# Two transformer layers: three attention branches, gated merge and product-key experts

A Trainium2 kernel in raw Bass, and a series of changes to it. Each change is traced through the code, then its result is given.

The kernel runs two layers in a loop on every engine, with SP streaming weight chunks through the four slots of `raw`. ACT writes the high part of each chunk into `w_hi`, DVE writes the remainder of most of them into `w_lo`, and `product` on PE is three matmuls. Most intermediate data are views of one `arena` tensor whose words are reused from phase to phase. In the softmax phase DVE writes masked scores into `sring`, ACT exponentiates them, DVE normalises them and PE transposes them. Counting semaphores such as `w_ready`, `hi_ready`, `smax_ready` and `probT_mm` are what order the engines.

## The inputs

The reference program's inputs, by name, type and shape:

~~~text
x: float32 [1, 256, 1024]
norm1_g: float32 [2, 1024]
w_in: float32 [2, 1024, 7680]
a_qnorm_g: float32 [2, 64]
a_knorm_g: float32 [2, 64]
lam_q1: float32 [2, 64]
lam_k1: float32 [2, 64]
lam_q2: float32 [2, 64]
lam_k2: float32 [2, 64]
a_subln_g: float32 [2, 128]
b_qnorm_g: float32 [2, 64]
b_knorm_g: float32 [2, 64]
b_rel_bias: float32 [2, 8, 257]
w_branch: float32 [2, 3, 512, 1024]
w_out: float32 [2, 1024, 1024]
norm2_g: float32 [2, 1024]
peer_wq: float32 [2, 1024, 2048]
peer_subkeys: float32 [2, 2, 8, 128, 128]
peer_u: float32 [2, 16384, 1024]
peer_v: float32 [2, 16384, 1024]
~~~

## The kernel

This version passes the check below. Parts that the changes do not touch are left out, as marked.

~~~python
import math
from contextlib import ExitStack
import numpy as np
import concourse.bass as bass
from concourse import mybir
D, T, LAYERS = 1024, 256, 2
P = 128
TT = T // P
KC = D // P
HD = 64
A_HEADS, B_HEADS, C_HEADS = 4, 8, 8
PEER_HEADS, KEYS, TOPK = 8, 128, 16
REL = 128
SLOTS, SLOT = 4, 1024
N_QKV, N_GATE, N_BR, N_OUT, N_WQ = 36, 24, 12, 8, 16
N_STREAM = N_QKV + N_GATE + N_BR + N_OUT + N_WQ
PAIRS = KEYS // 2
EARLY = 18
LATE = PAIRS - EARLY
N_EARLY = 2 * EARLY
N_LAYER = N_STREAM + 4 * PAIRS
N_DVE = N_LAYER - N_EARLY
N_V = N_STREAM + 4 * LATE
ROUNDS = N_LAYER // SLOTS
N_USED = 27 + 12 + 6 + 8
UP_ORDER = (2, 1, 0)
GROUP = 8
EPS = 1e-6
SCALE = HD ** -0.5
NEG = -1e30
C_N1, C_N2, C_SUB, C_LAMI, C_OML, C_COS, C_SIN = 0, 8, 16, 17, 18, 19, 35
C_GAIN, C_LAM = 51, 307
N_PAR = 563
TOK, VV, QKT, GATE, YT, MRG, BIAS, SCR = 0, 6144, 9216, 15360, 21504, 24576, 26624, 28672
ROPE, LAMW, PAR, MASKS = MRG, MRG + 256, SCR + 3072, SCR + 3072 + 608
SRING, PTR, YSQ, YAN, UPT = 0, 2048, 3072, 4096, 5120
PQT, SSB, CAND, EQ, TOPV, TOPI, TOPF, BV, BP, PAB, PABF, BEST_D = (
    0, 4096, 9216, 11264, 13312, 13824, 14336, 14848, 15104, 15360, 15872, 16384)
EQ2 = 16896
class Signal:
    def __init__(self, sem, per_layer, start=0):
        self.sem, self.per_layer, self.start = sem, per_layer, start
    def at(self, layer, n):
        return layer * self.per_layer + (self.start + n)
class Count:
    def __init__(self):
        self.n = 0
    def one(self, ins):
        self.n += 1
def build(nc, x_in, stream, w_u, w_v, subk, params, bias_in, out):
    F = mybir.dt.float32
    FR = mybir.dt.float32r
    U32 = mybir.dt.uint32
    BF = mybir.dt.bfloat16
    ALU = mybir.AluOpType
    ACT = mybir.ActivationFunctionType
    AX = mybir.AxisListType
    ctx = ExitStack()
    with ctx:
        def sb(name, shape, dt=F):
            return ctx.enter_context(nc.sbuf_tensor(name, shape, dt))
        def sem(name):
            return ctx.enter_context(nc.semaphore(name))
        def overlay(*tensors):
            with ExitStack() as region:
                return [region.enter_context(nc.sbuf_tensor(n, shape, dt)) for n, shape, dt in tensors]
        ident = sb("ident", [P, P])
        iota = sb("iota", [P, P])
        blockmask = sb("blockmask", [P, 2 * P])
# ... lines 70 to 90 left out
        g_part_b = sb("g_part_b", [P, 2 * EARLY, 4])
        hot_w_0, key_of = overlay(("hot_w_0", [P, 3, KEYS, GROUP], BF), ("key_of", [P, KEYS, GROUP], BF))
        hot_w = (hot_w_0, hot_w_1)
        wgt_hi, wgt_lo = overlay(("wgt_hi", [P, 2, 512], FR), ("wgt_lo", [P, 2, 512], FR))
        x = sb("x", [P, TT, D])
        route, g_part_a = overlay(("route", [P, 3, T], F), ("g_part_a", [P, 2 * EARLY, 4], F))
        act_h = sb("act_h", [P, 2, 512])
        _, m_hi, m_lo = overlay(("at_tok", [P, TOK + 8], F), ("m_hi", [P, KC, T], FR), ("m_lo", [P, KC, T], FR))
        _, y_hi, y_lo = overlay(("at_qkt", [P, QKT], F), ("y_hi", [P, 3, 4, T], FR), ("y_lo", [P, 3, 4, T], FR))
        arena = sb("arena", [P, KEYS * T])
        ps = ctx.enter_context(nc.psum_tensor("ps", [P, 8, 512], F))
        def view(off, *shape):
            n = int(np.prod(shape))
            v = arena[:, off:off + n]
            names = "abcd"[:len(shape)]
            if len(shape) == 1:
                return v
            spec = f"p ({' '.join(names)}) -> p {' '.join(names)}"
            return v.rearrange(spec, **dict(zip(names, shape)))
        tok = view(TOK, 6, TT, 512)
        vals = view(VV, 3, TT, 512)
        qkT = view(QKT, 6, 4, T)
        gates = view(GATE, 24, T)
        yT = view(YT, 3, 4, T)
        merged = view(MRG, KC, T)
        xs = view(MRG, TT, D)
        bias = view(BIAS, B_HEADS, T)
        subT = view(BIAS, 16, P)
        sq = view(QKT, 8, 512)
        nsq = view(SCR, TT, D)
        cz = view(SCR, 6, 512)
        ctmp = view(TOK + 4096, 3, 512)
        ce = view(YT, 6, 512)
        sring = view(SRING, 4, 2, 256)
        ptr = view(PTR, 2, 512)
        ysq = view(YSQ, 2, 512)
        yan = view(YAN, 2, 512)
        upt = view(UPT, 2, 512)
        pqT = view(PQT, 16, T)
        scores = view(SSB, TT, 16, P)
        cand = view(CAND, 8, 16, 16)
        eq = view(EQ, 8, 16, 16)
        eq2 = view(EQ2, 8, 16, 16)
        topv = view(TOPV, TT, 16, 16)
        topi = view(TOPI, TT, 16, 16).bitcast(U32)
        topf = view(TOPF, TT, 16, 16)
        bestv = view(BV, TT, 8, 16)
        bestp = view(BP, TT, 8, 16).bitcast(U32)
        pab = view(PAB, 2, 8, 16).bitcast(U32)
        pabf = view(PABF, 2, 8, 16)
        bd = view(BEST_D, TT, 128)
        rt_tok = view(EQ2 + 2048, TT, 3, P)
        G = view(0, KEYS, T)
        htmp = view(TOK, 4, 512)
        par = view(PAR, N_PAR)
        strict, below, ones = (view(MASKS + P * k, P) for k in range(3))
        rope_t = view(ROPE, 2, 8, 16)
        lam_w = view(LAMW, 2, HD)
        nmax, rsum, rinv = (view(MRG + 384 + 32 * k, 16, 2) for k in range(3))
        x_loaded = sem("x_loaded")
        w_loaded = [Signal(sem(f"w_loaded{s}"), ROUNDS * 16) for s in range(SLOTS)]
        hi_ready = Signal(sem("hi_ready"), N_LAYER, SLOTS)
        w_ready = Signal(sem("w_ready"), N_DVE, SLOTS)
        early_ready = Signal(sem("early_ready"), N_EARLY)
        early_mm = Signal(sem("early_mm"), EARLY)
        early_gelu = Signal(sem("early_gelu"), EARLY, 2)
        part_ready = Signal(sem("part_ready"), 64)
# ... lines 158 to 189 left out
        prob_ready = Signal(sem("prob_ready"), 16)
        probT_mm = Signal(sem("probT_mm"), 16)
        probT_ready = Signal(sem("probT_ready"), 16)
        mix_mm = Signal(sem("mix_mm"), 16)
# ... lines 194 to 230 left out
        def proj_bank(m):
            if m >= M_G8:
                return (1, 1, 0, 1)[m - M_G8]
            return m % 8 if m < 18 else (m - 18) % 4
        def gate_m(g):
            return (M_G0, M_G4, M_G8)[g // 4] + g % 4
        def used(n):
            if n < N_QKV:
                cb, k = n // 4, n % 4
                return (proj_mm, 2 * cb + 2) if k == 3 else (w_used, 3 * cb + k + 1)
            n -= N_QKV
            if n < N_GATE:
                return (proj_mm, gate_m(n // 2) + 1) if n % 2 else (w_used, 27 + n // 2 + 1)
# ... lines 244 to 251 left out
        SCORE_BANK = (2, 6)
        GATE_STEPS = (0, 1, 2, 3, 7, 8, 11, 12)
        def by_head(i):
            return (i % 8) // 4, i % 4
        def c_heads(c):
            if c < 2:
                return 1, c, [c + 2 * j for j in range(4)]
            par_, g = (c - 2) % 2, (c - 2) // 2
            return 0, par_, [par_ + 4 * g, par_ + 4 * g + 2]
# ... lines 261 to 264 left out
            def load(layer, n, slot, source, early=False):
                if early:
                    sp.wait_ge(early_ready.sem, early_ready.at(layer, n))
                else:
                    sp.wait_ge(w_ready.sem, w_ready.at(layer, n))
                sp.sem_inc(seen_sp, 1)
                sp.dma_start(raw[:, slot, :], source).then_inc(w_loaded[slot].sem, 16)
# ... lines 272 to 277 left out
                def load_u(j, n, slot, early=False):
                    load(layer, n, slot, w_u[bass.ds(layer * KEYS + j, 1), :, :].rearrange("a p n -> p (a n)"), early)
                def load_v(j, n, slot):
                    load(layer, n, slot, w_v[bass.ds(layer, 1), :, bass.ds(j, 1), :].rearrange(
                        "a p b n -> p (a b n)"))
# ... lines 283 to 307 left out
            def fill(t, value):
                own.one(nc.gpsimd.memset(t, value).then_inc(pool_chain, 1))
# ... lines 310 to 334 left out
                def inverse_root(dst, src, count, wait_for, n, ready):
                    pool.wait_ge(wait_for.sem, wait_for.at(layer, n))
                    pool.sem_inc(seen_pool, 1)
                    own.one(nc.gpsimd.tensor_scalar(dst, src, 1.0 / count, EPS, ALU.mult, ALU.add).then_inc(pool_chain, 1))
                    pool.wait_ge(pool_chain, own.n)
                    nc.gpsimd.tensor_tensor(dst, dst, half_neg[:, 0:dst.shape[-1]], ALU.pow
                                            ).then_inc(ready.sem, 1)
# ... lines 342 to 371 left out
        def _(pe):
# ... lines 373 to 375 left out
            def product(out_, left, right, start, stop, group=False):
                mm(out_, left[0], right[0], start=start, stop=False, skip_group_check=group)
                mm(out_, left[0], right[1], start=False, stop=False, skip_group_check=group)
                return mm(out_, left[1], right[0], start=False, stop=stop, skip_group_check=group)
            pe.wait_ge(constants, 1)
            def transposes(dst, src, count):
                for q in range(count):
                    last = nc.tensor.transpose(dst[:, q * P:(q + 1) * P], src[:, q * P:(q + 1) * P], ident[:])
                return last
            with pe.Fori(0, LAYERS) as layer:
                def norm_transposes(which):
                    for n in range(4):
                        t, half = n // 2, n % 2
                        if half == 0:
                            pe.wait_ge(xs_ready.sem, xs_ready.at(layer, 2 * which + t + 1))
                        transposes(ps[:, n, :], xs[:, t, half * 512:(half + 1) * 512], 4
                                   ).then_inc(normT_mm.sem, 1)
# ... lines 393 to 408 left out
                def by_feature(bank, n0, signal, parts=(0, 1)):
                    for c2 in parts:
                        pe.wait_ge(w_ready.sem, w_ready.at(layer, n0 + c2 + 1))
                        for kc in range(KC):
                            last = product(ps[:, bank, c2 * T:(c2 + 1) * T],
                                           [w[:, (n0 + c2) % SLOTS, kc * P:(kc + 1) * P] for w in (w_hi, w_lo)],
                                           [h[:, kc, :] for h in (hT_hi, hT_lo)], start=(kc == 0), stop=(kc == KC - 1))
                        last.then_inc((w_used if c2 == 0 else signal).sem, 1)
# ... lines 417 to 419 left out
                    def bank_free(t):
                        if 2 * cb + t >= 8:
                            pe.wait_ge(proj_ev.sem, proj_ev.at(layer, 2 * cb + t - 7))
                    by_token((hT_hi, hT_lo), lambda t: proj_bank(2 * cb + t), 4 * cb, proj_mm, bank_free)
                def feature_tile(m, ten, t):
                    transposes(ps[:, proj_bank(m), :], tok[:, ten, t, :], 4).then_inc(proj_mm.sem, 1)
# ... lines 426 to 428 left out
                def gate_tiles(g0):
                    for g in range(g0, g0 + 4):
                        pe.wait_ge(proj_ev.sem, proj_ev.at(layer, gate_m(g) - 3))
                        by_feature(proj_bank(gate_m(g)), N_QKV + 2 * g, proj_mm)
                gate_tiles(0)
                for c in range(6):
# ... lines 435 to 457 left out
                for r in range(8):
                    pe.wait_ge(proj_ev.sem, proj_ev.at(layer, M_ABT + r - 3))
                    pe.wait_ge(qk_normed.sem, qk_normed.at(layer, r + 1))
                    feature_tile(M_ABT + r, r // 2, r % 2)
                pe.wait_ge(a_ready.sem, a_ready.at(layer, 6))
                for o in range(2):
                    for h in range(4 * o, 4 * o + 4):
                        par_, rows = h % 2, slice(64 * (h % 2), 64 * (h % 2) + 64)
                        at = ((h // 2) % 2) * T
                        mm(ps[rows, 4 + o, at:at + T], vals[:, 2, 0, h * HD:(h + 1) * HD],
                           cz[:, 2 + par_ + 2 * (h // 4), ((h // 2) % 2) * T:((h // 2) % 2 + 1) * T],
                           start=True, stop=False)
                        last = mm(ps[rows, 4 + o, at + P:at + T], vals[:, 2, 1, h * HD:(h + 1) * HD],
                                  cz[:, par_, (h // 2) * P:(h // 2 + 1) * P], start=False, stop=True)
                    last.then_inc(cout_mm.sem, 1)
                def score(i):
                    t, ch = by_head(i)
                    q_, k_ = (0, 1) if i < 8 else (2, 3)
                    for c in range(2):
                        rows = slice(64 * c, 64 * c + 64)
                        last = mm(ps[:, SCORE_BANK[i % 2] + c, 0:(t + 1) * P],
                                  qkT[rows, q_, ch, t * P:(t + 1) * P], qkT[rows, k_, ch, 0:(t + 1) * P],
                                  start=True, stop=True)
                    last.then_inc(score_mm.sem, 1)
                def prob_transposes(i):
                    t, _ = by_head(i)
                    pe.wait_ge(prob_ready.sem, prob_ready.at(layer, i + 1))
                    if i >= 2:
                        pe.wait_ge(probT_ready.sem, probT_ready.at(layer, i - 1))
                    elif i == 0:
                        pe.wait_ge(yc_ready.sem, yc_ready.at(layer, 2))
                    for c in range(1 if i < 8 else 2):
                        last = transposes(ps[:, 4 + i % 2, c * (t + 1) * P:(c + 1) * (t + 1) * P],
                                          sring[:, i % 4, c, :], t + 1)
                    last.then_inc(probT_mm.sem, 1)
                def mix(i):
                    t, ch = by_head(i)
                    pe.wait_ge(probT_ready.sem, probT_ready.at(layer, i + 1))
                    if i >= 8 and ch == 0:
                        pe.wait_ge(ya_normed.sem, ya_normed.at(layer, t + 1))
                    if i < 8:
                        for kt in range(t + 1):
                            last = mm(ps[:, t, ch * P:(ch + 1) * P], ptr[:, i % 2, kt * P:(kt + 1) * P],
                                      vals[:, 0, kt, ch * P:(ch + 1) * P], start=(kt == 0), stop=(kt == t))
                    else:
                        for c in range(2):
                            h = 2 * ch + c
                            for kt in range(t + 1):
                                at = (c * (t + 1) + kt) * P
                                last = mm(ps[64 * c:64 * c + 64, t, ch * P:(ch + 1) * P],
                                          vals[:, 1, kt, h * HD:(h + 1) * HD], ptr[:, i % 2, at:at + P],
                                          start=(kt == 0), stop=(kt == t))
                    last.then_inc(mix_mm.sem, 1)
                pe.wait_ge(proj_ev.sem, proj_ev.at(layer, 44))
                score(0)
                score(1)
                for i in range(16):
                    if i + 2 < 16:
                        pe.wait_ge(smax_ready.sem, smax_ready.at(layer, i + 1))
                        score(i + 2)
                    prob_transposes(i)
                    if i:
                        mix(i - 1)
                    if i in GATE_STEPS:
                        g, c2 = 8 + GATE_STEPS.index(i) // 2, GATE_STEPS.index(i) % 2
                        if c2 == 0:
                            pe.wait_ge(proj_ev.sem, proj_ev.at(layer, gate_m(g)))
                            if g >= 10:
                                pe.wait_ge(ya_normed.sem, ya_normed.at(layer, g - 9))
                        by_feature(proj_bank(gate_m(g)), N_QKV + 2 * g, proj_mm, (c2,))
                mix(15)
                pe.wait_ge(probT_ready.sem, probT_ready.at(layer, 16))
# ... lines 530 to 533 left out
                for u in range(12):
                    n = N_QKV + N_GATE + u
                    if u % 4 == 0:
                        pe.wait_ge(y_split.sem, y_split.at(layer, u // 4 + 1))
# ... lines 538 to 599 left out
                def hidden(p, k, slot, n):
                    pe.wait_ge(gelu_ready.sem, gelu_ready.at(layer, p - 1))
                    for e in range(2):
                        pe.wait_ge(w_ready.sem, w_ready.at(layer, n + (e + 1)))
                        for kc in range(KC):
                            last = product(ps[:, k, e * T:(e + 1) * T],
                                           [w[:, slot + e, kc * P:(kc + 1) * P] for w in (w_hi, w_lo)],
                                           [h[:, kc, :] for h in (hT_hi, hT_lo)], start=(kc == 0), stop=(kc == KC - 1))
                    last.then_inc(h_mm.sem, 1)
# ... lines 609 to 619 left out
                def u_and_v(p, k):
                    hidden(p + 1, 1 - k, 2, p * 4 + (N_STREAM + 2))
                    expert_out(p, k, 0, p * 4 + (N_STREAM + 4))
# ... lines 623 to 635 left out
        def _(act):
# ... lines 637 to 642 left out
            with act.Fori(0, LAYERS) as layer:
# ... lines 644 to 646 left out
                act.dma_start(bias[:].rearrange("p a b -> p (a b)"),
                              bias_in[bass.ds(layer, 1), :, :].rearrange("a p n -> p (a n)")).then_inc(bias_loaded.sem, 16)
                def split(n):
                    if n < SLOTS:
                        act.wait_ge(v_mm.sem, v_mm.at(layer, n // 2 - 1))
                    else:
                        sig, count = used(n - SLOTS)
                        act.wait_ge(sig.sem, sig.at(layer, count))
                    w = w_loaded[n % SLOTS]
                    act.wait_ge(w.sem, w.at(layer, 16 * (n // SLOTS + 1)))
                    f(w_hi[:, n % SLOTS, :], raw[:, n % SLOTS, :], ACT.Copy).then_inc(hi_ready.sem, 1)
                def square_sums():
                    for t in range(TT):
                        f(nsq[:, t, :], x[:, t, :], ACT.Square, accum_out=ssq[:, t:t + 1]
                          ).then_inc(squared.sem, 1)
                square_sums()
                for n in range(SLOTS):
                    split(n)
                act.wait_ge(lam_sum.sem, lam_sum.at(layer, 1))
                f(lam[:, 2:4], lam[:, 0:2], ACT.Exp).then_inc(lam_exp.sem, 1)
# ... lines 667 to 669 left out
                for m in range(18):
                    cb, t = m // 2, m % 2
                    if t == 0:
                        for k in range(4):
                            split(4 * cb + k + SLOTS)
                    act.wait_ge(proj_mm.sem, proj_mm.at(layer, m + 1))
                    if cb in normed:
# ... lines 677 to 679 left out
                def take_feature_tile(m, ten, t):
                    act.wait_ge(proj_mm.sem, proj_mm.at(layer, m + 1))
                    f(qkT[:, ten, :, t * P:(t + 1) * P], ps[:, proj_bank(m), :].rearrange("p (a b) -> p a b", a=4),
                      ACT.Copy).then_inc(proj_ev.sem, 1)
                def take_gate(g):
                    act.wait_ge(proj_mm.sem, proj_mm.at(layer, gate_m(g) + 1))
                    f(gates[:, 2 * g:2 * g + 2, :], ps[:, proj_bank(gate_m(g)), :].rearrange(
                        "p (a b) -> p a b", a=2), ACT.Copy).then_inc(proj_ev.sem, 1)
                def take_gates(g0):
                    for g in range(g0, g0 + 4):
                        for k in range(2):
                            split(N_QKV + 2 * g + k + SLOTS)
                        take_gate(g)
                for r in range(4):
                    take_feature_tile(M_CT + r, 4 + r // 2, r % 2)
                take_gates(0)
                for c in range(6):
                    act.wait_ge(proj_mm.sem, proj_mm.at(layer, M_CZ + c + 1))
                    own.one(f(ce[:, c, :], ps[:, proj_bank(M_CZ + c), :], ACT.Abs, scale=SCALE).then_inc(act_chain, 1))
                    f(cz[:, c, :], ps[:, proj_bank(M_CZ + c), :], ACT.Copy, scale=SCALE
                      ).then_inc(proj_ev.sem, 1)
                following = iter(range(N_QKV + 8 + SLOTS, N_QKV + 16 + SLOTS))
                act.wait_ge(act_chain, own.n)
                for i in range(2):
                    own.one(f(ce[:, 3 * i:3 * i + 3, :], ce[:, 3 * i:3 * i + 3, :], ACT.Exp, scale=-1.0).then_inc(act_chain, 1))
                    split(next(following))
                for i in range(2):
                    act.wait_ge(act_chain, own.n)
                    f(ce[:, 3 * i:3 * i + 3, :], ce[:, 3 * i:3 * i + 3, :], ACT.Ln, bias=1.0
                      ).then_inc(logs_ready.sem, 1)
                    split(next(following))
                for n in following:
                    split(n)
                for g in range(4, 8):
                    take_gate(g)
                for c in range(6):
                    act.wait_ge(loga_ready.sem, loga_ready.at(layer, c + 1))
                    f(cz[:, c, :], cz[:, c, :], ACT.Exp).then_inc(a_exp.sem, 1)
                act.wait_ge(ss_ready.sem, ss_ready.at(layer, 8))
                for r in range(8):
                    take_feature_tile(M_ABT + r, r // 2, r % 2)
                for o in range(2):
                    act.wait_ge(cout_mm.sem, cout_mm.at(layer, o + 1))
                    f(yT[:, 2, 2 * o:2 * o + 2, :], ps[:, 4 + o, :].rearrange("p (a b) -> p a b", a=2),
                      ACT.Copy).then_inc(yc_ready.sem, 1)
                def take_probT(i):
                    t, _ = by_head(i)
                    n = (1 if i < 8 else 2) * (t + 1) * P
                    act.wait_ge(probT_mm.sem, probT_mm.at(layer, i + 1))
                    if i >= 2:
                        act.wait_ge(mix_mm.sem, mix_mm.at(layer, i - 1))
                    f(ptr[:, i % 2, 0:n], ps[:, 4 + i % 2, 0:n], ACT.Copy).then_inc(probT_ready.sem, 1)
                def take_yb(t):
                    act.wait_ge(mix_mm.sem, mix_mm.at(layer, 12 + 4 * t))
                    f(yT[:, 1, :, t * P:(t + 1) * P], ps[:, t, :].rearrange("p (a b) -> p a b", a=4), ACT.Copy
                      ).then_inc(yb_ready.sem, 1)
                for i in range(16):
                    t, _ = by_head(i)
                    act.wait_ge(smax_ready.sem, smax_ready.at(layer, i + 1))
                    for c in range(2):
                        s = sring[:, i % 4, c, 0:(t + 1) * P]
                        last = f(s, s, ACT.Exp, bias=nmax[:, i, c:c + 1], accum_out=rsum[:, i, c:c + 1])
                    last.then_inc(exp_ready.sem, 1)
                    if i - 1 in GATE_STEPS[1::2]:
                        take_gate(8 + GATE_STEPS.index(i - 1) // 2)
                    if i:
                        take_probT(i - 1)
                    if i - 1 in GATE_STEPS:
                        split(N_QKV + 16 + GATE_STEPS.index(i - 1) + SLOTS)
                    if i in (5, 9):
                        t = (i - 5) // 4
                        act.wait_ge(mix_mm.sem, mix_mm.at(layer, 4 * (t + 1)))
                        f(ysq[:, t, :], ps[:, t, :], ACT.Square).then_inc(ya_sq.sem, 1)
                    if i == 14:
                        take_yb(0)
                act.dma_start(subT[:].rearrange("p a b -> p (a b)"),
                              subk[bass.ds(layer, 1), :, :].rearrange("a p n -> p (a n)")
                              ).then_inc(subk_loaded.sem, 16)
                take_probT(15)
                take_yb(1)
                act.wait_ge(proj_ev.sem, proj_ev.at(layer, 48))
                for b in UP_ORDER:
                    f(gates[:, 8 * b:8 * b + 8, :], gates[:, 8 * b:8 * b + 8, :], ACT.Sigmoid
                      ).then_inc(gate_ready.sem, 1)
                for n in range(N_STREAM - N_WQ - N_OUT - N_BR, N_STREAM - N_WQ):
                    split(n + SLOTS)
                act.wait_ge(x_mid.sem, x_mid.at(layer, 4))
                square_sums()
                def split_e(slot, rnd, sig, count):
                    act.wait_ge(sig.sem, sig.at(layer, count))
                    act.wait_ge(w_loaded[slot].sem, w_loaded[slot].at(layer, rnd * 16 + 16))
                    f(w_hi[:, slot, :], raw[:, slot, :], ACT.Copy).then_inc(hi_ready.sem, 1)
                for n in range(N_WQ // 2):
                    if n < 6:
                        for k in range(2):
                            split(N_STREAM - N_WQ + 2 * n + k + SLOTS)
                    if n == 7:
                        for e in range(2):
# ... lines 778 to 785 left out
                def early_pair(q, k, rnd, first=False):
                    for e in range(2):
                        sig, count = used(N_STREAM - 2 + e) if first else (early_mm, q)
                        split_e(2 * (1 - k) + e, rnd, sig, count)
                    act.wait_ge(early_mm.sem, early_mm.at(layer, q + 1))
                    f(G[:, bass.ds(q * 2 + 2 * LATE, 2), :] if not first else G[:, 2 * LATE:2 * LATE + 2, :],
                      ps[:, 2 + k, :].rearrange("p (a b) -> p a b", a=2), ACT.Gelu).then_inc(early_gelu.sem, 1)
                def early_pairs(q0, count):
                    with act.Fori(0, count // 2) as r:
                        for k in range(2):
                            early_pair(r * 2 + (q0 + k), 1 - k, r + (N_STREAM // SLOTS + (q0 + k + 1) // 2))
                def exponents(t):
                    act.wait_ge(best_ready.sem, best_ready.at(layer, t + 1))
                    f(bd[:, t, :], bd[:, t, :], ACT.Exp).then_inc(best_exp.sem, 1)
# ... lines 800 to 822 left out
                FIRST = (N_STREAM + N_EARLY) // SLOTS
# ... lines 824 to 851 left out
        def _(dve):
# ... lines 853 to 858 left out
            with dve.Fori(0, LAYERS) as layer:
                def split(n):
                    for i in n:
                        dve.wait_ge(hi_ready.sem, hi_ready.at(layer, i + 1))
                        v.tensor_tensor(w_lo[:, i % SLOTS, :], raw[:, i % SLOTS, :],
                                        w_hi[:, i % SLOTS, :].bitcast(F), ALU.subtract).then_inc(w_ready.sem, 1)
# ... lines 865 to 888 left out
                norm(0)
                split(range(SLOTS))
                dve.wait_ge(normT_mm.sem, normT_mm.at(layer, 4))
                own.one(v.tensor_tensor(lam_w[:], par[:, C_LAM:C_LAM + 128].rearrange("p (a b) -> p a b", a=2),
# ... lines 893 to 901 left out
                def head_sums(i):
                    dve.wait_ge(sq_ready.sem, sq_ready.at(layer, i + 1))
                    v.tensor_reduce(qk_ss[:, i, :], sq[:, i, :].rearrange("p (h d) -> p h d", h=8), AX.X, ALU.add
                                    ).then_inc(ss_ready.sem, 1)
# ... lines 906 to 927 left out
                        dve.wait_ge(dve_chain, own.n)
                        v.tensor_tensor(z[:, :, 0:8], rope_t[:, 0, :, 0:8], rope_t[:, 1, :, 8:16], ALU.subtract)
                        last = v.tensor_tensor(z[:, :, 8:16], rope_t[:, 0, :, 8:16], rope_t[:, 1, :, 0:8], ALU.add)
                    last.then_inc(qk_normed.sem, 1)
                summed = 0
                for cb in range(9):
                    split(range(4 * cb + SLOTS, 4 * cb + 2 * SLOTS))
                    if cb in (1, 2, 4, 5):
                        for t in range(TT):
                            head_sums(summed)
                            if summed:
                                head_norm(summed - 1)
                            summed += 1
                    if cb == 6:
                        head_norm(7)
                for n in range(N_QKV, N_QKV + 8, 2):
                    split((n + SLOTS, n + 1 + SLOTS))
                following = iter(range(N_QKV + 8 + SLOTS, N_QKV + 16 + SLOTS))
                for _ in range(2):
                    split((next(following),))
                for i in range(2):
                    part = slice(3 * i, 3 * i + 3)
                    dve.wait_ge(logs_ready.sem, logs_ready.at(layer, i + 1))
                    if i == 0:
                        dve.wait_ge(masks_ready.sem, masks_ready.at(layer, 1))
                        dve.sem_inc(seen_dve, 1)
                    own.one(v.tensor_scalar(ctmp[:], cz[:, part, :], 0.0, None, ALU.max).then_inc(dve_chain, 1))
                    split((next(following),))
                    dve.wait_ge(dve_chain, own.n)
                    flat = ce[:, part, :].rearrange("p a b -> p (a b)")
                    zflat = cz[:, part, :].rearrange("p a b -> p (a b)")
                    own.one(v.scalar_tensor_tensor(out=flat, in0=ctmp[:].rearrange("p a b -> p (a b)"), scalar=-1.0,
                                                     in1=flat, op0=ALU.mult, op1=ALU.subtract).then_inc(dve_chain, 1))
                    split((next(following),))
                    dve.wait_ge(dve_chain, own.n)
                    own.one(v.tensor_tensor(zflat, zflat, flat, ALU.add).then_inc(dve_chain, 1))
                    dve.wait_ge(dve_chain, own.n)
                    if i == 0:
                        blocks = ce[:, 0:2, :].rearrange("p a (h q) -> p (a h) q", q=P)
                        v.tensor_tensor(blocks, blocks, strict.unsqueeze(1).broadcast_to([P, 8, P]), ALU.mult)
                        blocks = ce[:, 2, :].rearrange("p (h q) -> p h q", q=T)[:, :, 0:P]
                        last = v.tensor_tensor(blocks, blocks, strict.unsqueeze(1).broadcast_to([P, 2, P]),
                                               ALU.mult)
                    else:
                        blocks = ce[:, 3:6, :].rearrange("p a (h q) -> p (a h) q", q=T)[:, :, 0:P]
                        last = v.tensor_tensor(blocks, blocks, strict.unsqueeze(1).broadcast_to([P, 6, P]),
                                               ALU.mult)
                    last.then_inc(keep_ready.sem, 1)
                dve.wait_ge(dve_chain, own.n)
                split(following)
                for c in range(6):
                    dve.wait_ge(later_mm.sem, later_mm.at(layer, c + 1))
                    v.tensor_tensor(cz[:, c, :], cz[:, c, :], ps[:, 4 + c % 2, :], ALU.add
                                    ).then_inc(loga_ready.sem, 1)
                for c in range(6):
                    dve.wait_ge(a_exp.sem, a_exp.at(layer, c + 1))
                    n = P if c < 2 else T
                    blocks = cz[:, c, :].rearrange("p (h q) -> p h q", q=n)[:, :, 0:P]
                    v.tensor_tensor(blocks, blocks, strict.unsqueeze(1).broadcast_to([P, 512 // n, P]), ALU.mult
                                    ).then_inc(a_ready.sem, 1)
                dve.wait_ge(bias_ready.sem, bias_ready.at(layer, 1))
                dve.sem_inc(seen_dve, 1)
                def score_max(i):
                    t, ch = by_head(i)
                    n, off = (t + 1) * P, (1 - t) * P
                    s = sring[:, i % 4, :, 0:n]
                    if i >= 4:
                        dve.wait_ge(probT_mm.sem, probT_mm.at(layer, i - 3))
                    dve.wait_ge(score_mm.sem, score_mm.at(layer, i + 1))
                    add = (blockmask[:, off:off + n].unsqueeze(1).broadcast_to([P, 2, n]) if i < 8
                           else bias[:, 2 * ch:2 * ch + 2, off:off + n])
                    own.one(v.scalar_tensor_tensor(out=s, in0=ps[:, SCORE_BANK[i % 2]:SCORE_BANK[i % 2] + 2, 0:n],
                                                     scalar=SCALE, in1=add, op0=ALU.mult, op1=ALU.add).then_inc(dve_chain, 1))
                    dve.wait_ge(dve_chain, own.n)
                    v.tensor_reduce(nmax[:, i, :], s, AX.X, ALU.max, negate=True).then_inc(smax_ready.sem, 1)
                def probabilities(i):
                    t, _ = by_head(i)
                    s = [sring[:, i % 4, c, 0:(t + 1) * P] for c in range(2)]
                    dve.wait_ge(exp_ready.sem, exp_ready.at(layer, i + 1))
                    own.one(v.reciprocal(rinv[:, i, :], rsum[:, i, :]).then_inc(dve_chain, 1))
                    dve.wait_ge(dve_chain, own.n)
                    if i < 8:
                        own.one(v.tensor_scalar(rinv[:, i, 1:2], rinv[:, i, 1:2], lam[:, 5:6], None, ALU.mult).then_inc(dve_chain, 1))
                        own.one(v.tensor_scalar(s[0], s[0], rinv[:, i, 0:1], None, ALU.mult).then_inc(dve_chain, 1))
                        dve.wait_ge(dve_chain, own.n)
                        last = v.scalar_tensor_tensor(out=s[0], in0=s[1], scalar=rinv[:, i, 1:2], in1=s[0],
                                                      op0=ALU.mult, op1=ALU.add)
                    else:
                        v.tensor_scalar(s[0], s[0], rinv[:, i, 0:1], None, ALU.mult)
                        last = v.tensor_scalar(s[1], s[1], rinv[:, i, 1:2], None, ALU.mult)
                    last.then_inc(prob_ready.sem, 1)
                def ya_sums(t):
                    dve.wait_ge(ya_sq.sem, ya_sq.at(layer, t + 1))
                    v.tensor_reduce(ya_ss[:, t, :], ysq[:, t, :].rearrange("p (h d) -> p h d", h=4), AX.X, ALU.add
                                    ).then_inc(ya_ssr.sem, 1)
                def ya_norm(t):
                    dve.wait_ge(ya_rsr.sem, ya_rsr.at(layer, t + 1))
                    v.tensor_tensor(yan[:, t, :].rearrange("p (h d) -> p h d", h=4),
                                    ps[:, t, :].rearrange("p (h d) -> p h d", h=4),
                                    ya_rs[:, t, :].unsqueeze(2).broadcast_to([P, 4, P]), ALU.mult
                                    ).then_inc(ya_normed.sem, 1)
                score_max(0)
                score_max(1)
                for i in range(16):
                    if i + 2 < 16:
                        score_max(i + 2)
                    probabilities(i)
                    if i - 2 in GATE_STEPS:
                        split((N_QKV + 16 + GATE_STEPS.index(i - 2) + SLOTS,))
                    if i in (5, 9):
                        ya_sums((i - 5) // 4)
                    if i in (6, 10):
                        ya_norm((i - 6) // 4)
                for t in range(TT):
                    dve.wait_ge(yaT_mm.sem, yaT_mm.at(layer, t + 1))
                    v.tensor_scalar(yT[:, 0, :, t * P:(t + 1) * P], ps[:, 4 + t, :].rearrange("p (a b) -> p a b", a=4),
                                    par[:, C_SUB:C_SUB + 1], par[:, C_OML:C_OML + 1], ALU.mult, ALU.mult
                                    ).then_inc(ya_ready.sem, 1)
                for b, done in ((2, yc_ready), (1, yb_ready), (0, ya_ready)):
                    dve.wait_ge(done.sem, done.at(layer, 2))
                    own.one(v.tensor_copy(y_hi[:, b, :, :], yT[:, b, :, :]).then_inc(dve_chain, 1))
                    dve.wait_ge(dve_chain, own.n)
                    v.tensor_tensor(y_lo[:, b, :, :], yT[:, b, :, :], y_hi[:, b, :, :].bitcast(F), ALU.subtract
                                    ).then_inc(y_split.sem, 1)
                for u in range(12):
                    split((N_STREAM - N_WQ - N_OUT - N_BR + u + SLOTS,))
                    d0 = (u % 4) * 2
                    b = UP_ORDER[u // 4]
                    if u % 4 == 0:
                        dve.wait_ge(gate_ready.sem, gate_ready.at(layer, u // 4 + 1))
                    dve.wait_ge(up_mm.sem, up_mm.at(layer, u + 1))
                    part = merged[:, d0:d0 + 2, :]
                    dst = part if u < 4 else upt[:, u % 2, :].rearrange("p (a b) -> p a b", a=2)
                    v.tensor_tensor(dst, ps[:, u % 4, :].rearrange("p (a b) -> p a b", a=2),
                                    gates[:, 8 * b + d0:8 * b + d0 + 2, :], ALU.mult).then_inc(up_taken.sem, 1)
                    if u >= 4:
                        dve.wait_ge(up_taken.sem, up_taken.at(layer, u + 1))
                        dve.wait_ge(dve_chain, own.n)
                        own.one(v.tensor_tensor(part, part, dst, ALU.add).then_inc(dve_chain, 1))
                    if u >= 8:
# ... lines 1068 to 1072 left out
                for n in range(N_OUT):
                    split((N_STREAM - N_WQ - N_OUT + n + SLOTS,))
                for n in range(4):
                    c, t = n // 2, n % 2
# ... lines 1077 to 1080 left out
                for n in range(12):
                    split((N_STREAM - N_WQ + n + SLOTS,))
                def top(values, best, where_):
                    for r, vals_ in enumerate(values):
# ... lines 1085 to 1180 left out
                def split_e(n, slot):
                    dve.wait_ge(hi_ready.sem, hi_ready.at(layer, n + (N_EARLY + 1)))
                    v.tensor_tensor(w_lo[:, slot, :], raw[:, slot, :], w_hi[:, slot, :].bitcast(F), ALU.subtract
                                    ).then_inc(w_ready.sem, 1)
# ... lines 1185 to 1196 left out
                def experts(p, k, at):
                    for e in range(2):
                        split_e(p * 4 + (N_STREAM + 2 + e), 2 + e)
                    weigh(p, k, at)
                    for e in range(2):
                        split_e(p * 4 + (N_STREAM + 4 + e), e)
# ... lines 1203 to 1234 left out
def kernel(x, norm1_g, w_in, a_qnorm_g, a_knorm_g, lam_q1, lam_k1, lam_q2, lam_k2, a_subln_g, b_qnorm_g,
# ... lines 1236 to 1238 left out
    L = LAYERS
    f32 = np.float32
    def arr(a):
        return np.asarray(a)
    def chunk_pairs(w, blocks):
        return w.reshape(L, 4, 2, P, blocks, 512).transpose(0, 4, 1, 3, 2, 5).reshape(L, 4 * blocks, P, SLOT)
    def columns(w):
        n = w.shape[-1] // P
        return w.reshape(L, KC, P, n, P).transpose(0, 3, 2, 1, 4).reshape(L, n, P, SLOT)
# ... lines 1248 to 1258 left out
    def everywhere(a):
        return np.broadcast_to(a[:, None, :], (L, P, a.shape[-1]))
# ... lines 1261 to 1264 left out
    def table(a):
        return np.broadcast_to(a.astype(f32).reshape(TT, P, 8).transpose(1, 0, 2).reshape(1, P, 16), (L, P, 16))
# ... lines 1267 to 1282 left out
    args = [nc.dram_tensor(k, a.shape, mybir.dt.from_np(a.dtype), kind="ExternalInput").ap()
            for k, a in arrays.items()]
    out = nc.dram_tensor("out_0", (P, TT, D), mybir.dt.float32, kind="ExternalOutput").ap()
# ... lines 1286 to 1289 left out
~~~

## The check

Each version is built for the chip and then run in the instruction-level simulator with its race detector on. The run must end, and the outputs must be finite and agree with the reference within bounds. A version can fail by a data race (a PSUM bank conflict among them), a semaphore race, a deadlock, NaN or inf, wrong values, a read of memory that it has not written, or a refusal by the build. The simulator fills memory that was never written with NaN and refuses most reads of bytes that still belong to an earlier tile.

## Change 1, to the kernel above

~~~diff
--- before.py
+++ after.py
@@ -33,7 +33,7 @@
 N_PAR = 563
 TOK, VV, QKT, GATE, YT, MRG, BIAS, SCR = 0, 6144, 9216, 15360, 21504, 24576, 26624, 28672
 ROPE, LAMW, PAR, MASKS = MRG, MRG + 256, SCR + 3072, SCR + 3072 + 608
-SRING, PTR, YSQ, YAN, UPT = 0, 2048, 3072, 4096, 5120
+SRING, PTR, YSQ, YAN, UPT = 0, 1536, 2560, 3584, 4608
 PQT, SSB, CAND, EQ, TOPV, TOPI, TOPF, BV, BP, PAB, PABF, BEST_D = (
     0, 4096, 9216, 11264, 13312, 13824, 14336, 14848, 15104, 15360, 15872, 16384)
 EQ2 = 16896
@@ -121,7 +121,7 @@
         cz = view(SCR, 6, 512)
         ctmp = view(TOK + 4096, 3, 512)
         ce = view(YT, 6, 512)
-        sring = view(SRING, 4, 2, 256)
+        sring = view(SRING, 3, 2, 256)
         ptr = view(PTR, 2, 512)
         ysq = view(YSQ, 2, 512)
         yan = view(YAN, 2, 512)
@@ -488,7 +488,7 @@
                         pe.wait_ge(yc_ready.sem, yc_ready.at(layer, 2))
                     for c in range(1 if i < 8 else 2):
                         last = transposes(ps[:, 4 + i % 2, c * (t + 1) * P:(c + 1) * (t + 1) * P],
-                                          sring[:, i % 4, c, :], t + 1)
+                                          sring[:, i % 3, c, :], t + 1)
                     last.then_inc(probT_mm.sem, 1)
                 def mix(i):
                     t, ch = by_head(i)
@@ -737,7 +737,7 @@
                     t, _ = by_head(i)
                     act.wait_ge(smax_ready.sem, smax_ready.at(layer, i + 1))
                     for c in range(2):
-                        s = sring[:, i % 4, c, 0:(t + 1) * P]
+                        s = sring[:, i % 3, c, 0:(t + 1) * P]
                         last = f(s, s, ACT.Exp, bias=nmax[:, i, c:c + 1], accum_out=rsum[:, i, c:c + 1])
                     last.then_inc(exp_ready.sem, 1)
                     if i - 1 in GATE_STEPS[1::2]:
@@ -990,9 +990,9 @@
                 def score_max(i):
                     t, ch = by_head(i)
                     n, off = (t + 1) * P, (1 - t) * P
-                    s = sring[:, i % 4, :, 0:n]
-                    if i >= 4:
-                        dve.wait_ge(probT_mm.sem, probT_mm.at(layer, i - 3))
+                    s = sring[:, i % 3, :, 0:n]
+                    if i >= 3:
+                        dve.wait_ge(probT_mm.sem, probT_mm.at(layer, i - 2))
                     dve.wait_ge(score_mm.sem, score_mm.at(layer, i + 1))
                     add = (blockmask[:, off:off + n].unsqueeze(1).broadcast_to([P, 2, n]) if i < 8
                            else bias[:, 2 * ch:2 * ch + 2, off:off + n])
@@ -1002,7 +1002,7 @@
                     v.tensor_reduce(nmax[:, i, :], s, AX.X, ALU.max, negate=True).then_inc(smax_ready.sem, 1)
                 def probabilities(i):
                     t, _ = by_head(i)
-                    s = [sring[:, i % 4, c, 0:(t + 1) * P] for c in range(2)]
+                    s = [sring[:, i % 3, c, 0:(t + 1) * P] for c in range(2)]
                     dve.wait_ge(exp_ready.sem, exp_ready.at(layer, i + 1))
                     own.one(v.reciprocal(rinv[:, i, :], rsum[:, i, :]).then_inc(dve_chain, 1))
                     dve.wait_ge(dve_chain, own.n)
@@ -1029,9 +1029,9 @@
                 score_max(0)
                 score_max(1)
                 for i in range(16):
+                    probabilities(i)
                     if i + 2 < 16:
                         score_max(i + 2)
-                    probabilities(i)
                     if i - 2 in GATE_STEPS:
                         split((N_QKV + 16 + GATE_STEPS.index(i - 2) + SLOTS,))
                     if i in (5, 9):
~~~

The change cuts `sring` from four slots to three, moves `PTR`, `YSQ`, `YAN` and `UPT` down by 512, and puts `probabilities(i)` ahead of `score_max(i + 2)`. Two things are to be checked: whether the `probT_mm` wait in `score_max` covers the last read of the slot being rewritten and can be met in the new order, and whether the moved buffers overlap no live data in the arena.

For step `i`, `score_max` fills the slot, `Exp` follows on `smax_ready`, `probabilities` on `exp_ready` and `prob_transposes` on `prob_ready`; all four index `i % 3`. The previous owner is step i-3. `probT_mm.at(layer, i - 2)` is the count its transposes raise, and the Trainium skill's TensorE page says matmuls complete in program order, so the slot's last read is covered. In the new order `score_max(i + 2)` needs the transposes of step i-1. They precede `score(i + 2)` on PE, and `probabilities(i - 1)` ran one iteration earlier. `probabilities(i)` needs `Exp` of step i, fed by `score_max(i)` two iterations earlier or, for steps 0 and 1, before the loop. Each wait can be met.

The ranges are now `sring` 0-1535, `ptr` 1536-2559, `ysq` 2560-3583, `yan` 3584-4607 and `upt` 4608-5631: adjoining, and below `VV` at 6144. `m_hi` and `m_lo`, freed by `overlay` before `arena` is allocated, end at word 4103, short of `upt`, which is live while `merged` is formed. PE's `feature_tile(M_ABT + r, r // 2, r % 2)` reads of `tok` tensors 0 to 3 precede `score(0)`; ACT awaits the transposes of tensors 4 and 5 in `take_feature_tile(M_CT + r, 4 + r // 2, r % 2)`, before its `logs_ready` lets DVE write `ctmp`. `sring` is first written after `score_mm`, `ptr` after `probT_mm`, and the others later. DVE waits on `dve_chain` after its last `ctmp` read, before the softmax loop. No live word is overwritten.

Verdict: it passes the check.

Result: the version passed the check.

## Change 2, on top of change 1

~~~diff
--- before.py
+++ after.py
@@ -33,7 +33,7 @@
 N_PAR = 563
 TOK, VV, QKT, GATE, YT, MRG, BIAS, SCR = 0, 6144, 9216, 15360, 21504, 24576, 26624, 28672
 ROPE, LAMW, PAR, MASKS = MRG, MRG + 256, SCR + 3072, SCR + 3072 + 608
-SRING, PTR, YSQ, YAN, UPT = 0, 1536, 2560, 3584, 4608
+SRING, PTR, YSQ, YAN, UPT = 0, 2048, 3072, 4096, 5120
 PQT, SSB, CAND, EQ, TOPV, TOPI, TOPF, BV, BP, PAB, PABF, BEST_D = (
     0, 4096, 9216, 11264, 13312, 13824, 14336, 14848, 15104, 15360, 15872, 16384)
 EQ2 = 16896
@@ -121,7 +121,7 @@
         cz = view(SCR, 6, 512)
         ctmp = view(TOK + 4096, 3, 512)
         ce = view(YT, 6, 512)
-        sring = view(SRING, 3, 2, 256)
+        sring = view(SRING, 4, 2, 256)
         ptr = view(PTR, 2, 512)
         ysq = view(YSQ, 2, 512)
         yan = view(YAN, 2, 512)
@@ -488,7 +488,7 @@
                         pe.wait_ge(yc_ready.sem, yc_ready.at(layer, 2))
                     for c in range(1 if i < 8 else 2):
                         last = transposes(ps[:, 4 + i % 2, c * (t + 1) * P:(c + 1) * (t + 1) * P],
-                                          sring[:, i % 3, c, :], t + 1)
+                                          sring[:, i % 4, c, :], t + 1)
                     last.then_inc(probT_mm.sem, 1)
                 def mix(i):
                     t, ch = by_head(i)
@@ -737,7 +737,7 @@
                     t, _ = by_head(i)
                     act.wait_ge(smax_ready.sem, smax_ready.at(layer, i + 1))
                     for c in range(2):
-                        s = sring[:, i % 3, c, 0:(t + 1) * P]
+                        s = sring[:, i % 4, c, 0:(t + 1) * P]
                         last = f(s, s, ACT.Exp, bias=nmax[:, i, c:c + 1], accum_out=rsum[:, i, c:c + 1])
                     last.then_inc(exp_ready.sem, 1)
                     if i - 1 in GATE_STEPS[1::2]:
@@ -974,7 +974,7 @@
                                                ALU.mult)
                     last.then_inc(keep_ready.sem, 1)
                 dve.wait_ge(dve_chain, own.n)
-                split(following)
+                split(range(N_QKV + 8 + SLOTS, N_QKV + 16 + SLOTS))
                 for c in range(6):
                     dve.wait_ge(later_mm.sem, later_mm.at(layer, c + 1))
                     v.tensor_tensor(cz[:, c, :], cz[:, c, :], ps[:, 4 + c % 2, :], ALU.add
@@ -1029,9 +1029,9 @@
                 score_max(0)
                 score_max(1)
                 for i in range(16):
-                    probabilities(i)
                     if i + 2 < 16:
                         score_max(i + 2)
+                    probabilities(i)
                     if i - 2 in GATE_STEPS:
                         split((N_QKV + 16 + GATE_STEPS.index(i - 2) + SLOTS,))
                     if i in (5, 9):
~~~

The change restores the four-slot `sring` view, its offsets, the `i % 4` index on PE and ACT, and the earlier loop order, and replaces `split(following)` by a `split` over an explicit range. Two things are to be checked: whether `score_max`, the `Exp`, `probabilities` and `prob_transposes` address the same `sring` slot for each `i`, and whether `w_ready` rises exactly once per weight chunk.

`score_max` still takes `sring[:, i % 3, :, 0:n]` and `probabilities` still takes `sring[:, i % 3, c, 0:(t + 1) * P]`, while `Exp` and `prob_transposes` now use `i % 4`. Steps 0 to 2 agree. At step 3 DVE writes slot 0 while ACT and PE use slot 3, which is a fault inside the softmax loop.

On DVE, `following` runs over chunks 48 to 55. Two are taken before the `logs_ready` loop and two in each of its two passes, so 48 to 53 are split when the new line starts again at 48. That gives eight increments of `w_ready` where two remained due.

The first repeated call waits for `hi_ready.at(layer, 49)`, long since met, and reads `raw[:, 0, :]`. DVE's strongest `hi_ready` wait is chunk 53's, which covers slot 0's load of chunk 52 and no later one. DVE's own `split` of 52 has raised `w_ready`, the count on which `load` refills `raw`, so the DMA of chunk 56 into slot 0 is unordered with this read. It precedes `score_max(0)`, so it is met before the slot mismatch.

Verdict: it fails with a data race.

Result: the version failed with a data race.

~~~text
RaceCondition: Single-core race (core 0)
READ(raw) without proper synchronization with prior op WRITE(raw) that updates w_loaded0 to 240, but this READ only waited on w_loaded0 >= 224. The prior op is SDMA packets on HWDGE queue of SP (qSPDynamicHW) engines 0,1,2,3,4,5,6,7,8,9,10,11,12,13,14,15 (#57 on engine 0).
Prior Instruction I-81 :  SP DMACopy out=[dt.float32@raw_set:[[4096, 128], [1, 1024]], R64[SP_bcreg0_lo:SP_bcreg0_hi]] in=[dt.float32@in_stream_set:R[SP_tmp_79][[1024, 128], [1, 1024]], R64[SP_bcreg0_lo:SP_bcreg0_hi]] queue=qSPDynamicHW mode=Copy oob_is_err=True cce_op=AluOpType.bypass single_packet=False ant_dge_precooked=True  update:S[w_loaded0]+=16
[cut]
~~~

## Change 3, to the kernel above

~~~diff
--- before.py
+++ after.py
@@ -958,7 +958,6 @@
                     zflat = cz[:, part, :].rearrange("p a b -> p (a b)")
                     own.one(v.scalar_tensor_tensor(out=flat, in0=ctmp[:].rearrange("p a b -> p (a b)"), scalar=-1.0,
                                                      in1=flat, op0=ALU.mult, op1=ALU.subtract).then_inc(dve_chain, 1))
-                    split((next(following),))
                     dve.wait_ge(dve_chain, own.n)
                     own.one(v.tensor_tensor(zflat, zflat, flat, ALU.add).then_inc(dve_chain, 1))
                     dve.wait_ge(dve_chain, own.n)
@@ -974,7 +973,7 @@
                                                ALU.mult)
                     last.then_inc(keep_ready.sem, 1)
                 dve.wait_ge(dve_chain, own.n)
-                split(following)
+                split(range(N_QKV + 8 + SLOTS, N_QKV + 16 + SLOTS))
                 for c in range(6):
                     dve.wait_ge(later_mm.sem, later_mm.at(layer, c + 1))
                     v.tensor_tensor(cz[:, c, :], cz[:, c, :], ps[:, 4 + c % 2, :], ALU.add
@@ -985,14 +984,15 @@
                     blocks = cz[:, c, :].rearrange("p (h q) -> p h q", q=n)[:, :, 0:P]
                     v.tensor_tensor(blocks, blocks, strict.unsqueeze(1).broadcast_to([P, 512 // n, P]), ALU.mult
                                     ).then_inc(a_ready.sem, 1)
+                split(range(N_QKV + 16 + SLOTS, N_QKV + 24 + SLOTS))
                 dve.wait_ge(bias_ready.sem, bias_ready.at(layer, 1))
                 dve.sem_inc(seen_dve, 1)
                 def score_max(i):
                     t, ch = by_head(i)
                     n, off = (t + 1) * P, (1 - t) * P
-                    s = sring[:, i % 4, :, 0:n]
-                    if i >= 4:
-                        dve.wait_ge(probT_mm.sem, probT_mm.at(layer, i - 3))
+                    s = sring[:, i % 3, :, 0:n]
+                    if i >= 3:
+                        dve.wait_ge(probT_mm.sem, probT_mm.at(layer, i - 2))
                     dve.wait_ge(score_mm.sem, score_mm.at(layer, i + 1))
                     add = (blockmask[:, off:off + n].unsqueeze(1).broadcast_to([P, 2, n]) if i < 8
                            else bias[:, 2 * ch:2 * ch + 2, off:off + n])
~~~

The change drops one `split` from the `logs_ready` loop, gives two explicit ranges to `split` calls before the softmax loop, and makes `score_max` use `i % 3` with an earlier `probT_mm` wait. Two things are to be checked: whether ACT can raise each `hi_ready` count those `split` calls await before `score_max(0)` runs, and whether `score_max` writes the `sring` slot its consumers read.

Before its softmax loop ACT splits chunks up to 55; chunk 56 follows at its step 1, behind `smax_ready.at(layer, i + 1)`. DVE's second range, 56 to 63, stands ahead of `score_max(0)`, which alone starts `smax_ready`. DVE would wait for ACT and ACT for DVE: a deadlock.

The first range comes earlier on DVE. `following` gave 48 and 49 before the `logs_ready` loop and now one chunk in each of two passes, 50 and 51. The range then begins at 48 again. `hi_ready.at(layer, 49)` is already met, so nothing holds the subtract that reads `raw[:, 0, :]`. DVE's strongest `hi_ready` wait is chunk 51's, which covers slot 0's load of chunk 48 only. The first `split` of 48 raised `w_ready`, the count on which `load` refills `raw`, so the DMA of chunk 52 into slot 0 is unordered with the read.

`score_max` also writes slot `i % 3` while `Exp`, `probabilities` and `prob_transposes` use `i % 4`, parting at step 3. Both other faults lie further down DVE's program, so the race on `raw` is met first.

Verdict: it fails with a data race.

Result: the version failed with a data race.

~~~text
RaceCondition: Single-core race (core 0)
READ(raw) without proper synchronization with prior op WRITE(raw) that updates w_loaded0 to 224, but this READ only waited on w_loaded0 >= 208. The prior op is SDMA packets on HWDGE queue of SP (qSPDynamicHW) engines 0,1,2,3,4,5,6,7,8,9,10,11,12,13,14,15 (#53 on engine 0).
Prior Instruction I-81 :  SP DMACopy out=[dt.float32@raw_set:[[4096, 128], [1, 1024]], R64[SP_bcreg0_lo:SP_bcreg0_hi]] in=[dt.float32@in_stream_set:R[SP_tmp_79][[1024, 128], [1, 1024]], R64[SP_bcreg0_lo:SP_bcreg0_hi]] queue=qSPDynamicHW mode=Copy oob_is_err=True cce_op=AluOpType.bypass single_packet=False ant_dge_precooked=True  update:S[w_loaded0]+=16
[cut]
~~~
